# A change to a kernel

A Trainium2 kernel in Tile. Each change is traced through the code before it is run; then its result is given, and at the end why.

## The inputs

From the reference program:

~~~python
D_MODEL = 1024
BATCH = 1
SEQ = 256
DEPTH = 2
HEAD_DIM = 64
D_MIX = D_MODEL
N_HEADS_A = 4
N_HEADS_B = 4
N_HEADS_C = D_MIX // HEAD_DIM - N_HEADS_A - N_HEADS_B
ROPE_DIM = HEAD_DIM // 4
ROPE_THETA = 500000.0
MOBA_BLOCK = 256
MOBA_TOPK = 3
DSA_TOPK = 256
IDX_HEADS = 8
IDX_DIM = 64
Q_BLOCK = 128
D_FF = 2816
N_MOD = 9
RMS_EPS = 1e-6
NEG = -1e30
SPLIT_SIZES = (N_HEADS_A * HEAD_DIM, N_HEADS_A * HEAD_DIM, N_HEADS_A * HEAD_DIM,
               N_HEADS_B * HEAD_DIM, N_HEADS_B * HEAD_DIM, N_HEADS_B * HEAD_DIM,
               IDX_HEADS * IDX_DIM, IDX_DIM, IDX_HEADS,
               N_HEADS_C * HEAD_DIM, N_HEADS_C * HEAD_DIM, N_HEADS_C * HEAD_DIM)
D_IN = sum(SPLIT_SIZES)
DEPTH_2 = 4
N_MIXERS = 3
N_A = (DEPTH_2 + 2) // 3
N_B = (DEPTH_2 + 1) // 3
N_C = DEPTH_2 // 3
EPS = 1e-6
CONV_W = 4
N_MEM = 256
M_D_INNER = 2 * D_MODEL
M_HEAD_DIM = 64
M_HEADS = M_D_INNER // M_HEAD_DIM
M_GROUPS = 8
M_STATE = 128
M_IN = M_D_INNER + M_CONV_DIM + M_HEADS
def setup_inputs(seed=0):
    out = dict(first_inputs(seed))
    for name, value in second_inputs(seed + 1).items():
        if name != "x":
            out[name + "_2"] = value
    return out
def setup_inputs(seed=0):
    import zlib
    import numpy as np
    out = dict(_drawn_inputs(seed))
    spreads = {}
    factors = {'qk_g': 8.0,
     'out_g': 3.321,
     'ln_xattn_2': 8.0,
     'ln_mem_2': 8.0,
     'ln_ffn_2': 2.743,
     'm_conv_b_2': 6.522,
     'm_d_2': 4.96,
     'm_norm_w_2': 3.453,
     'h_lower_bounds_2': 8.0,
     'h_norm_w_2': 7.475,
     'g_a_log_2': 2.693,
     'g_norm_w_2': 8.0,
     'f_conv_b_2': 8.0}
    for name, (base, spread) in spreads.items():
        noise = np.random.default_rng([zlib.crc32(name.encode()), seed]).standard_normal(out[name].shape)
        drawn = base * np.exp(spread * noise) if base else spread * noise
        out[name] = __import__('jax').numpy.asarray(drawn.astype(out[name].dtype))
    for name, factor in factors.items():
        out[name] = (out[name] * factor).astype(out[name].dtype)
    return out
~~~

## The kernel

This version passes the check below. Parts that the changes do not touch are left out, as marked.

~~~python
from contextlib import ExitStack, contextmanager
import numpy as np
import concourse.bass as bass
import concourse.tile as tile
from concourse import mybir
F32 = mybir.dt.float32
F32R = mybir.dt.float32r
BF16 = mybir.dt.bfloat16
AF = mybir.ActivationFunctionType
OP = mybir.AluOpType
AX = mybir.AxisListType
PSUM = bass.MemoryType.PSUM
P = 128
T = 256
D = 1024
KC = D // P
FF = 2816
# ... lines 18 to 20 left out
BIG = -1e30
# ... lines 22 to 141 left out
class Normed:
    def __init__(self, net, e, sums, cols=False, out=None):
        self.net, self.e, self.sums, self.cols, self.out, self.r, self.then = net, e, sums, cols, out, None, None
    def finish(self):
        self.r = self.net.rstd(self.sums, self.cols, self.out)
        if self.then is not None:
            self.then()
class Net:
# ... lines 150 to 156 left out
        self.hp = pool("act", 1)
        self.tp = None
        self.ps = pool("ps", 2, space=PSUM)
        self.dp = pool("dram", 1, space=bass.MemoryType.DRAM)
        self.side = []
        self.pieces, self.share, self.first, self.r0 = 2, 0, False, None
# ... lines 163 to 168 left out
        before = self.tp
# ... lines 170 to 173 left out
    def name(self, s):
        self.n += 1
        return f"{s}{self.n}"
    def t(self, shape, tag, dtype=F32, bufs=None, pool=None):
        pool = pool or self.tp
        k = {} if bufs is None else {"bufs": bufs}
        return pool.tile(list(shape), dtype, tag=tag, name=self.name(tag), **k)
    def bank(self, tag, bufs):
        return self.ps.tile([P, 512], F32, tag=tag, name=self.name(tag), bufs=bufs)
    def acc_bank(self):
        return self.bank("acc", 4)
    def up_bank(self):
        return self.bank("up", 2)
    def ms_bank(self):
        return self.bank("ms", 2)
    def col(self, name, k=0, w=1):
        o = COFF[name] + k
        return self.cols[:, o : o + w]
    def split(self, src, hi, lo, engine=None):
        a = self.nc.scalar.activation(hi, src, AF.Copy)
        return a, (engine or self.nc.vector).tensor_tensor(lo, src, hi.bitcast(F32), op=OP.subtract)
    def slab(self, src, n=2048):
# ... lines 196 to 211 left out
    def up_slab(self, src):
        h, l = self.slab(src)
        return h.rearrange("p (k n) -> p k n", k=KC), l.rearrange("p (k n) -> p k n", k=KC)
    def down_slab(self, src):
        h, l = self.slab(src)
        return h.rearrange("p (k n) -> p k n", k=2), l.rearrange("p (k n) -> p k n", k=2)
    def mm(self, out, lhsT, rhs, start, stop):
        self.link(self.nc.tensor.matmul(out, lhsT=lhsT, rhs=rhs, start=start, stop=stop, skip_group_check=True))
# ... lines 220 to 224 left out
    def chained(self):
        before, self.chain = self.chain, True
        yield
        self.chain = before
# ... lines 229 to 232 left out
    def transpose(self, out, src, n=P):
        self.link(self.nc.tensor.transpose(out, src, self.ident[:n, :n]))
    def rsqrt(self, out, src, scale):
        self.act(out, src, AF.Ln, bias=self.eps, scale=scale)
        self.act(out, out, AF.Exp, scale=-0.5)
# ... lines 238 to 240 left out
        nc.vector.tensor_scalar(v, src, scale, EPS, op0=OP.mult, op1=OP.add)
# ... lines 242 to 252 left out
    def act(self, out, src, func, **k):
        name = "silu_and_others" if func == AF.Silu else "natural_log_exp_and_others"
        if name != self.table:
            self.loaded = self.nc.scalar.preload_act_table_set(name)
            for ins in self.used:
                self.after(self.loaded, ins)
            self.table, self.used = name, []
        self.used.append(self.after(self.nc.scalar.activation(out, src, func, **k), self.loaded))
    def silu(self, out, src, bias=0.0):
        self.act(out, src, AF.Silu, bias=bias)
# ... lines 263 to 277 left out
    def start_consts(self):
        nc, c = self.nc, self.cp
        self.ones = c.tile([P, P], F32, name="ones")
# ... lines 281 to 305 left out
        nc.vector.tensor_tensor(t, self.upper, self.ident, op=OP.subtract)
        nc.vector.tensor_scalar(self.causb, t, BIG, None, op0=OP.mult)
# ... lines 308 to 310 left out
        nc.vector.tensor_scalar(self.strictb, t, BIG, None, op0=OP.mult)
# ... lines 312 to 327 left out
        self.pieces = 2
# ... lines 329 to 390 left out
    def rstd(self, parts, cols=False, r=None):
        n = T + 2 if cols else T
        ss = self.ms_bank()[:, :n]
# ... lines 394 to 402 left out
    def parts_of(self, x, gain, eh, el, sums=True):
# ... lines 404 to 445 left out
    def scale(self, out, ps, r):
        n = out.shape[1]
        self.nc.vector.tensor_tensor(
            out, ps.rearrange("p (b t) -> p b t", b=n), r[:, :T].unsqueeze(1).to_broadcast([P, n, T]), op=OP.mult
        )
    def project(self, src, n, tag, bufs=2, bank=None):
        w = self.up_slab(src)
        ps = (bank or self.up_bank)()
        self.up_pair([ps[:, :T], ps[:, T:]], w, n)
        y = self.t([P, 2, T], tag, bufs=bufs)
        self.scale(y, ps, n.r)
        return y
    def accs(self):
        b = [self.acc_bank() for _ in range(4)]
        return [b[n // 2][:, (n % 2) * T : (n % 2 + 1) * T] for n in range(8)]
    def down_step(self, acc, w, j, g, first, last, banks=range(4)):
        for n in [2 * b + k for b in banks for k in range(2)]:
            c = slice(n * P, (n + 1) * P)
            self.mm3(acc[n], (w[0][:, j, c], w[1][:, j, c]), g, first and n % 2 == 0, last)
    def down_pair(self, acc, w, g, first, last):
        for banks in [range(b, b + 1) for b in range(4)] if last else [range(4)]:
            for j in range(2):
                self.down_step(acc, w, j, g(j), first and j == 0, last and j == 1, banks)
    def up_block(self, out, w, j, h, first, last=True):
        c = slice(j * P, (j + 1) * P)
        for k in range(KC):
            self.mm3(out, (w[0][:, k, c], w[1][:, k, c]), (h[0][:, k], h[1][:, k]), first and k == 0, last and k == KC - 1)
    def up_pair(self, out, w, n):
        if n.r is not None:
            for j in range(2):
                self.up_block(out[j], w, j, n.e, j == 0 or out[0].shape[-1] > T)
            return
        for high in (True, False):
            for k in range(KC):
                for j in range(2):
                    c = slice(j * P, (j + 1) * P)
                    if high:
                        self.mm(out[j], w[0][:, k, c], n.e[0][:, k], k == 0 and (j == 0 or out[0].shape[-1] > T), False)
                        self.mm(out[j], w[1][:, k, c], n.e[0][:, k], False, False)
                    else:
                        self.mm(out[j], w[0][:, k, c], n.e[1][:, k], False, k == KC - 1)
                if not high and k == 3:
                    with self.chained():
                        n.finish()
# ... lines 490 to 494 left out
    def residual(self, acc, gate=None):
        for n in range(8):
            if gate is None:
                self.nc.vector.tensor_tensor(self.x[:, n], acc[n], self.x[:, n], op=OP.add)
            else:
                self.nc.vector.scalar_tensor_tensor(
                    self.x[:, n], acc[n], gate[:, n : n + 1], self.x[:, n], op0=OP.mult, op1=OP.add
                )
    def glu(self, part, down, side):
        ns = FF // 256
# ... lines 505 to 508 left out
        for s in range(ns):
# ... lines 510 to 513 left out
            if s == 0:
                acc = self.accs()
# ... lines 516 to 521 left out
    def swiglu(self, l, i):
# ... lines 523 to 525 left out
        def part(s, g):
            s1 = self.t([P, 2, T], "s1")
            if s == 0:
                ps = [self.acc_bank() for _ in range(4)]
                for k, x in enumerate((w1, w3)):
                    w = self.up_slab(x[0])
                    self.up_pair([b[:, : T + 2] for b in ps[2 * k : 2 * k + 2]], w, e)
                self.early_done()
                y = self.t([P, 4, T], "gsc", bufs=1)
                c = self.t([P, 4], "gsh", bufs=1)
                for j in range(4):
                    self.scale(y[:, j : j + 1], ps[j][:, :T], e.r)
                    nc.vector.tensor_copy(c[:, j : j + 1], ps[j][:, T : T + 1])
                for j in range(2):
                    self.silu(s1[:, j], y[:, j], c[:, j : j + 1])
                    nc.vector.scalar_tensor_tensor(
                        g[:, j], y[:, 2 + j], c[:, 2 + j : 3 + j], s1[:, j], op0=OP.add, op1=OP.mult
                    )
                return
            ps = []
            for x in (w1, w3):
                w = self.up_slab(x[s])
                ps.append(self.up_bank())
                self.up_block(ps[-1][:, :T], w, 0, h, True)
                self.up_block(ps[-1][:, T:], w, 1, h, False)
            ps = [x.rearrange("p (b t) -> p b t", b=2) for x in ps]
            self.silu(s1, ps[0])
            nc.vector.tensor_tensor(g, ps[1], s1, op=OP.mult)
        acc = self.glu(part, a["w2"][l, i], lambda s: self.run_side(1 + s % 2))
# ... lines 555 to 558 left out
        ps = [self.up_bank()[:, :n] for _ in range(2)]
# ... lines 560 to 570 left out
    def rotate(self, q, t=None):
# ... lines 572 to 576 left out
        bc = lambda a, b: ro[:, :, a:b].unsqueeze(2).to_broadcast([P, z, n, b - a])
# ... lines 578 to 584 left out
        ps = self.up_bank()
        self.proj_pair(ps, self.up_slab(self.a["wtok"][l, n]), h)
        self.nc.scalar.activation(out, ps.rearrange("p (t n) -> p t n", t=2), AF.Copy)
    def qk_heads(self, l, n, k, h, dst):
# ... lines 589 to 591 left out
        sq = self.t([P, 2, T], "qsq", bufs=1)
        nc.gpsimd.tensor_tensor(sq, q, q, op=OP.mult)
        ss = self.t([P, 8], "qss")
# ... lines 595 to 599 left out
        nc.vector.tensor_tensor(q8, q8, r.unsqueeze(2).to_broadcast([P, 8, 64]), op=OP.mult)
# ... lines 601 to 608 left out
    def indexer(self, l, h):
# ... lines 610 to 613 left out
        for part in range(2):
# ... lines 615 to 637 left out
        for j in range(8):
# ... lines 639 to 644 left out
            for t, s in enumerate((slice(0, 128), slice(128, 384))):
                if j == 0:
                    nc.vector.tensor_scalar(sc[:, s], r[:, s], wi[:, t, j : j + 1], None, op0=OP.mult)
                else:
                    nc.vector.scalar_tensor_tensor(
                        sc[:, s], r[:, s], wi[:, t, j : j + 1], sc[:, s], op0=OP.mult, op1=OP.add
                    )
        bias = self.t([P, 384], "selb", BF16, bufs=1)
        for t, s in enumerate((slice(0, 128), slice(128, 384))):
            n = s.stop - s.start
            v = sc[:, s]
            nc.gpsimd.affine_select(
                v, v, pattern=[[-1, n]], compare_op=OP.is_ge, fill=BIG, base=t * P, channel_multiplier=1
# ... lines 658 to 662 left out
            nc.vector.tensor_scalar(bias[:, s], v, -2e38, BIG, op0=OP.is_gt, op1=OP.mult)
            nc.gpsimd.affine_select(
                bias[:, s], bias[:, s], pattern=[[-1, n]], compare_op=OP.is_ge, fill=BIG, base=t * P, channel_multiplier=1
            )
        return bias
    def softmax_head(self, qk, j, v, out, bias=None):
# ... lines 669 to 671 left out
        s = self.acc_bank()
        self.mm(s[:, 0:128], qk[o, p, 0:128], qk[o, 2 + p, 0:128], True, False)
        self.mm(s[:, 128:384], qk[o, p, 128:256], qk[o, 2 + p, :], False, False)
        if bias is None:
            self.mm(s[:, 0:128], self.identb, self.causb, False, True)
            self.mm(s[:, 256:384], self.identb, self.causb, False, True)
        else:
            self.mm(s[:, 0:384], self.identb, bias, False, True)
        m = self.t([P, 2], "smx")
        halves = (slice(0, 128), slice(128, 384))
        for t in range(2):
            nc.vector.tensor_reduce(m[:, t : t + 1], s[:, halves[t]], axis=AX.X, op=OP.max)
# ... lines 684 to 687 left out
        for t in range(2):
            self.act(
                e[:, halves[t]], s[:, halves[t]], AF.Exp, bias=nm[:, t : t + 1], scale=0.125, accum_out=l[:, t : t + 1]
# ... lines 691 to 693 left out
        for t in range(2):
            nc.vector.tensor_scalar(e[:, halves[t]], e[:, halves[t]], r[:, t : t + 1], None, op0=OP.mult)
# ... lines 696 to 702 left out
    def stick_head(self, q, k, v, out):
        nc = self.nc
        z = self.acc_bank()
# ... lines 706 to 712 left out
        self.act(e, e, AF.Exp, scale=-1.0)
        self.act(e, e, AF.Ln, bias=self.one, scale=1.0)
        sp = self.t([P, 384], "stp")
        nc.vector.scalar_tensor_tensor(sp, zz, 0.0, e, op0=OP.max, op1=OP.add)
# ... lines 717 to 720 left out
        self.act(a, zz, AF.Exp)
        self.mm(out, v[:, 0], a[:, 0:256], True, False)
        self.mm(out[:, 128:256], v[:, 1], a[:, 256:384], False, True)
    def head_norm(self, bank, l, p, oh, ol):
        nc = self.nc
        ps = bank[:, :T]
        sq = self.t([P, 2, T], "nsq", pool=self.hp, bufs=2)[:, 0]
        nc.scalar.activation(sq, ps, AF.Square)
        ss = bank[:, T:]
        self.mm(ss, self.block64, sq, False, True)
        r = self.t([P, T], "rstd", pool=self.hp, bufs=2)
        self.rsqrt(r, ss, 1.0 / 64)
        y = self.t([P, T], "hy", pool=self.hp, bufs=2)
        nc.vector.scalar_tensor_tensor(y, ps, self.col("out_g", l * 8 + p), r, op0=OP.mult, op1=OP.mult)
        self.split(y, oh[:, p], ol[:, p])
    def attention(self, l):
# ... lines 737 to 739 left out
        for p in range(2):
            w = self.up_slab(a["wqkc"][l, p])
            q = self.t([P, 2, T], "qkc")
            c = self.t([P, 2], "qkcs")
            ps = [self.acc_bank() for _ in range(2)]
            self.up_pair([b[:, : T + 2] for b in ps], w, e)
            for j in range(2):
                self.scale(q[:, j : j + 1], ps[j][:, :T], e.r)
                nc.vector.tensor_copy(c[:, j : j + 1], ps[j][:, T : T + 1])
                nc.gpsimd.tensor_scalar(q[:, j], q[:, j], c[:, j : j + 1], (0.125, 1.0)[j], op0=OP.add, op1=OP.mult)
            qkc.append(q)
# ... lines 751 to 753 left out
    def attention_heads(self, l, h, qkc):
# ... lines 755 to 757 left out
        bias = self.indexer(l, h)
        vc = self.t([P, 2, 512], "vc", bufs=1)
        for z in range(2):
# ... lines 761 to 769 left out
            for p in range(2):
                o = self.ms_bank()
                for j in range(2):
                    hd = 2 * p + j
                    self.softmax_head(
                        qk, hd, v[:, :, hd * 64 : hd * 64 + 64], o[64 * j : 64 * j + 64, :T], bias if z else None
                    )
                self.head_norm(o, l, 2 * z + p, oh, ol)
        for p in range(4):
            if p < 2:
                q = qkc[p]
            else:
                w = self.up_slab(a["wqkc"][l, p])
                qk = self.up_bank()
                self.up_block(qk[:, :T], w, 0, h, True)
                self.up_block(qk[:, T:], w, 1, h, False)
                q = self.t([P, 2, T], "qkd")
                nc.scalar.activation(q[:, 0], qk[:, :T], AF.Copy, scale=0.125)
                nc.scalar.activation(q[:, 1], qk[:, T:], AF.Copy)
            o = self.ms_bank()
            for j in range(2):
                hd = 2 * p + j
                r = slice(64 * j, 64 * j + 64)
                self.stick_head(q[r, 0], q[r, 1], vc[:, :, hd * 64 : hd * 64 + 64], o[r, :T])
            self.head_norm(o, l, 4 + p, oh, ol)
            self.run_side(2)
        self.out_proj(a["wout"][l], oh, ol, 4, self.mod_gate(l, 1, 1.0))
    def mem_load(self):
        m = self.t([P, KC, T], "mem", bufs=1)
        src = self.a["memT"].rearrange("p (k t) -> p k t", k=KC)
        for k in range(0, KC, 2):
            self.nc.sync.dma_start(m[:, k : k + 2], src[:, k : k + 2])
        return m
    def kv(self, i, m=None):
        nc, a = self.nc, self.a
        e = [self.t([P, KC, T], "m" + k, F32R, bufs=b) for k, b in (("h", 2), ("l", 1))]
        m = self.mem_load() if m is None else m
        n = Normed(self, e, self.parts_of(m, self.col("ln_mem", 8 * i, 8), *e, self.memr is None), True, self.memr_tile)
        n.r = self.memr
        for s in range(4):
            w = self.up_slab(a["xk"][i, s])
            ps = self.up_bank()
            self.up_pair([ps[:, :T], ps[:, T:]], w, n)
            self.memr = r = n.r
            k = self.t([P, 2, T], "kvo")
            self.scale(k, ps, r)
            nc.sync.dma_start(self.keys[i][:, s * 512 : (s + 1) * 512], k.rearrange("p b t -> p (b t)"))
            yield
        for s in range(4):
            ps = self.up_bank()
            self.proj_pair(ps, self.up_slab(a["xv"][i, s]), e)
            v = self.t([P, 2, T], "kvo")
            for t in range(2):
                nc.scalar.activation(v[:, t], ps[:, t * T : (t + 1) * T], AF.Copy, scale=r[:, T + t : T + t + 1])
# ... lines 824 to 835 left out
    def cross(self, i):
# ... lines 837 to 841 left out
        n = self.norm(self.col("ln_xattn", 8 * i, 8))
        oh = self.t([P, 8, T], "xoh", F32R, bufs=1)
        ol = self.t([P, 8, T], "xol", F32R, bufs=1)
        self.pieces = 4
        with self.chained():
            heads = [self.cross_head(hd, kT, v, n, a["xq"][i, hd], oh, ol) for hd in range(4)]
            def go(*hs):
                for h in hs:
                    next(heads[h], None)
            go(0, 0, 1, 1, 0, 2, 2, 0, 1, 3, 0, 3, 1, 2)
            acc = self.accs()
            w = [self.down_slab(a["xo"][i, s]) for s in range(2)]
            def down(s, j):
                self.down_step(acc, w[s], j, (oh[:, 2 * s + j], ol[:, 2 * s + j]), s == 0 and j == 0, False)
# ... lines 856 to 863 left out
            w.append(self.down_slab(a["xo"][i, 2]))
# ... lines 865 to 867 left out
            w = self.down_slab(a["xo"][i, 3])
            self.down_pair(acc, w, lambda j: (oh[:, 6 + j], ol[:, 6 + j]), False, True)
            self.residual(acc)
        self.pieces = 2
    def cross_head(self, hd, kT, v, n, src, oh, ol):
        nc = self.nc
        kv = []
        for x, tag in ((kT[:, 2 * hd : 2 * hd + 2], "xk"), (v[:, :, hd * T : (hd + 1) * T], "xv")):
            hi, lo = (self.t([P, 2, T], tag + k, F32R) for k in "hl")
            nc.scalar.activation(hi, x, AF.Copy)
            nc.gpsimd.tensor_tensor(lo, x, hi.bitcast(F32), op=OP.subtract)
            kv.append((hi, lo))
        (kh, kl), (vh, vl) = kv
        w = self.up_slab(src)
        ps = self.up_bank()
        if n.r is None:
            self.up_pair([ps[:, :T], ps[:, T:]], w, n)
            yield
        else:
            self.up_block(ps[:, :T], w, 0, n.e, True)
            yield
            self.up_block(ps[:, T:], w, 1, n.e, False)
        q = self.t([P, 2, T], "xq")
        self.scale(q, ps, n.r)
        qh, ql = (self.t([P, 2, T], "xq" + k, F32R) for k in "hl")
        self.split(q, qh, ql)
        yield
        bank = (self.acc_bank if hd < 2 else self.up_bank)()
        s = bank.rearrange("p (t m) -> p t m", t=2)
        for t in range(2):
            c = slice(t * P, (t + 1) * P)
            for b in range(2):
                self.mm3(
                    s[:, t], (qh[:, b, c], ql[:, b, c]), (kh[:, b], kl[:, b]),
                    t == 0 and b == 0, b == 1,
                )
        m = self.t([P, 2], "smx")
        nc.vector.tensor_reduce(m, s, axis=AX.X, op=OP.max)
        nm = self.t([P, 2], "snm")
        nc.vector.tensor_scalar(nm, m, -0.0625, None, op0=OP.mult)
        e = self.t([P, 2, T], "xe")
        l = self.t([P, 2], "sml")
        for t in range(2):
            self.act(e[:, t], s[:, t], AF.Exp, bias=nm[:, t : t + 1], scale=0.0625, accum_out=l[:, t : t + 1])
        r = self.t([P, 2], "smr")
        nc.vector.reciprocal(r, l)
        nc.vector.tensor_tensor(e, e, r.unsqueeze(2).to_broadcast([P, 2, T]), op=OP.mult)
        yield
        for mb in range(2):
            for t in range(2):
                k = (2 * mb + t) * P
                self.transpose(bank[:, k : k + P], e[:, t, mb * P : (mb + 1) * P])
        ph, pl = (self.t([P, 2, T], "xp" + k, F32R) for k in "hl")
        self.split(bank.rearrange("p (m t) -> p m t", m=2), ph, pl)
        yield
        o = self.ms_bank()
        for b in range(2):
            c = slice(b * P, (b + 1) * P)
            for mb in range(2):
                self.mm3(
                    o[:, b * T : (b + 1) * T], (vh[:, mb, c], vl[:, mb, c]), (ph[:, mb], pl[:, mb]),
                    b == 0 and mb == 0, mb == 1,
                )
        k = slice(2 * hd, 2 * hd + 2)
        self.split(o.rearrange("p (b t) -> p b t", b=2), oh[:, k], ol[:, k])
    def softplus(self, out, v, bias, n, tag):
        nc = self.nc
        e = self.t([P, T], tag)[:n]
        nc.scalar.activation(out, v, AF.Identity, bias=bias)
        nc.scalar.activation(e, out, AF.Abs)
        self.act(e, e, AF.Exp, scale=-1.0)
        self.act(e, e, AF.Ln, bias=self.one[:n])
        nc.vector.scalar_tensor_tensor(out, out, 0.0, e, op0=OP.max, op1=OP.add)
# ... lines 941 to 951 stand in the diff
        self.softplus(dd[:32], dt, self.col("m_dt_bias", ia)[:32], 32, "mspe")
# ... lines 953 to 1049 stand in the diff
                o = yp[64 * j : 64 * j + 64, b * T : (b + 1) * T]
                self.mm(o, xd[:, 0, k], ms[k][:, 0:256], b == 0, False)
# ... lines 1052 to 1076 stand in the diff
        lbs = self.col("h_lb", 0, 32).rearrange("p (l n) -> p l n", l=DEPTH2)
        mx = self.t([P, 8], "lbm", bufs=1)
        nc.vector.tensor_tensor(mx, lbs[:, 0], lbs[:, 1], op=OP.max)
        for l in range(2, DEPTH2):
            nc.vector.tensor_tensor(mx, mx, lbs[:, l], op=OP.max)
        le = self.t([P, DEPTH2, 8], "lbe", bufs=1)
        nc.vector.tensor_tensor(le, lbs, mx.unsqueeze(1).to_broadcast([P, DEPTH2, 8]), op=OP.subtract)
        self.act(le, le, AF.Exp)
        den = self.t([P, 8], "lbd", bufs=1)
        nc.vector.tensor_reduce(den, le.rearrange("p l n -> p n l"), axis=AX.X, op=OP.add)
        nc.vector.reciprocal(den, den)
        lb = self.t([P, 8], "lb", bufs=1)
        nc.vector.tensor_reduce(lb, le[:, 1 : i + 1].rearrange("p l n -> p n l"), axis=AX.X, op=OP.add)
        nc.vector.tensor_tensor(lb, lb, den, op=OP.mult)
        ln1 = self.t([P, 8], "lbn", bufs=1)
        self.act(ln1, lb, AF.Ln, bias=self.one, scale=-1.0)
        zeroed = self.t([P, 4, 512], "hz", bufs=1)
        nc.gpsimd.memset(zeroed, 0.0)
        yh = self.t([P, 8, T], "hyh", F32R, bufs=1)
        yl = self.t([P, 8, T], "hyl", F32R, bufs=1)
        self.pieces, self.share = 4, 1
        with self.chained():
            pairs = [self.hgrn_pair(p, n, lb, ln1, zeroed, yh, yl) for p in range(4)]
            turns = {}
            for p in range(4):
                for k in (3, 4, 6, 7, 8, 10, 11):
                    turns.setdefault(8 * p + k, []).append(pairs[p])
            acc = w = None
            for k in range(40):
                if k < 32:
                    next(pairs[k // 8])
                else:
                    s, j = divmod(k - 32, 2)
                    if k == 32:
                        acc = self.accs()
                    if j == 0:
                        w = self.down_slab(a["hout"][0, s])
                    if s < 3:
                        self.down_step(acc, w, j, (yh[:, 2 * s + j], yl[:, 2 * s + j]), k == 32, False)
                    elif j:
                        self.down_pair(acc, w, lambda j: (yh[:, 2 * s + j], yl[:, 2 * s + j]), False, True)
                for g in turns.get(k, []):
                    next(g)
            self.residual(acc)
        self.pieces, self.share = 2, 0
    def hgrn_project(self, src, n, tag, bufs):
        w = self.up_slab(src)
        ps = self.up_bank()
        if n.r is None:
            self.up_pair([ps[:, :T], ps[:, T:]], w, n)
            yield
        else:
            self.up_block(ps[:, :T], w, 0, n.e, True)
            yield
            self.up_block(ps[:, T:], w, 1, n.e, False)
        y = self.t([P, 2, T], tag, bufs=bufs)
        self.scale(y, ps, n.r)
        return y.rearrange("p b t -> p (b t)")
    def hgrn_pair(self, p, n, lb, ln1, zeroed, yh, yl):
        nc, a = self.nc, self.a
        src = lambda k: a["hin"][0, 4 * p + k]
        f = yield from self.hgrn_project(src(0), n, "hf", 1)
        e = self.t([P, 512], "he", bufs=1)
        self.act(e, f, AF.Exp, scale=-1.0)
        nc.vector.tensor_scalar(e, e, 1e35, 0.0, op0=OP.min, op1=OP.max)
        n1, n2 = self.t([P, 512], "hn1", bufs=1), self.t([P, 512], "hn2", bufs=1)
        for j in range(2):
            s = slice(j * T, (j + 1) * T)
            self.act(n1[:, s], e[:, s], AF.Ln, bias=self.one, scale=lb[:, 2 * p + j : 2 * p + j + 1])
        self.act(n2, e, AF.Ln, bias=self.one)
# ... lines 1147 to 1150 left out
        qc = yield from self.hgrn_project(src(1), n, "hqc", 2)
        yield
        tr = self.ms_bank()
# ... lines 1154 to 1158 left out
        gs = self.hgrn_project(src(2), n, "hg", 2)
        next(gs)
        yield
        gc = self.acc_bank()
# ... lines 1163 to 1166 left out
        self.act(e1, gc, AF.Exp)
# ... lines 1168 to 1173 left out
        nc.vector.tensor_tensor(r, r, n4[:, :, 1:4, 0], op=OP.add)
        self.act(r, r, AF.Exp)
        kc = self.t([P, 512], "hkc", bufs=1)
        for j in range(2):
            s = slice(j * T, (j + 1) * T)
            self.act(kc[:, s], u[:, s], AF.Exp, bias=ln1[:, 2 * p + j : 2 * p + j + 1])
        yield
        try:
            next(gs)
        except StopIteration as x:
            gs = x.value
        self.silu(qc, qc)
        self.silu(gs, gs)
        nc.vector.scalar_tensor_tensor(qc, qc, 128**-0.5, e1, op0=OP.mult, op1=OP.mult)
        yield
        w = self.up_slab(src(3))
        ps = self.up_bank()
        self.proj_half(ps, w, n.e, 0)
        yield
        tr = self.ms_bank()
# ... lines 1194 to 1205 left out
        for t in range(2):
            nc.scalar.activation(v[:, t], ps[:, t * T : (t + 1) * T], AF.Copy, scale=n.r[:, T + t : T + t + 1])
        yield
        am = (self.acc_bank if p < 3 else self.up_bank)()
# ... lines 1210 to 1214 left out
        mask = self.tri64.bitcast(mybir.dt.uint32)
        for b in range(4):
            nc.vector.copy_predicated(att[:, b // 2, b % 2], mask, am[:, b * P : (b + 1) * P])
        yield
        ups = [(self.acc_bank if p < 3 else self.ms_bank)() for _ in range(2)]
# ... lines 1220 to 1224 left out
        o = (self.acc_bank if p < 3 else self.up_bank)()
# ... lines 1226 to 1232 left out
        for c in range(3):
            s = self.t([P, 2, P], "hs", bufs=3)
            rb = r[:, :, c : c + 1].to_broadcast([P, 2, P])
            if c == 0:
                nc.vector.tensor_tensor(s, up[c], rb, op=OP.mult)
            else:
                nc.vector.tensor_tensor(s, up[c], st[-1], op=OP.add)
                nc.vector.tensor_tensor(s, s, rb, op=OP.mult)
            st.append(s)
# ... lines 1242 to 1246 left out
        sq = self.t([P, 2, T], "nsq", pool=self.hp, bufs=2).rearrange("p b t -> p (b t)")
        nc.scalar.activation(sq, o, AF.Square)
        yield
        ss = self.ms_bank()
        self.mm(ss, self.ones, sq, True, True)
        rs = self.t([P, 512], "hrs", bufs=1)
        self.rsqrt(rs, ss, 1.0 / P)
        y = rs
        nc.vector.scalar_tensor_tensor(y, o, self.col("h_norm_w"), rs, op0=OP.mult, op1=OP.mult)
        nc.gpsimd.tensor_tensor(y, y, gs, op=OP.mult)
        k = slice(2 * p, 2 * p + 2)
        self.split(y.rearrange("p (h t) -> p h t", h=2), yh[:, k], yl[:, k])
        yield
    def gdn(self, i):
        nc, a = self.nc, self.a
        h = self.norm(self.col("ln_mix", 8 * i, 8))
        d = {
# ... lines 1264 to 1268 left out
            "rec": self.dp.tile([8, P, 8, P], F32, name="grec"),
        }
        self.pieces = 4
        with self.chained(), self.phase("gvalues"):
# ... lines 1273 to 1277 left out
            with self.phase("gkeys"):
                self.share = 1
                gates = self.gdn_gates(h, d)
                turns = {1: [gates], 4: [gates], 5: [gates]}
                for n in range(0, 8, 2):
                    for k, g in ((6, n), (6, n + 1), (8, n), (9, n + 1)):
                        turns.setdefault(2 * n + k, []).append(keys[g])
                for k in range(22):
                    next(half)
                    for g in turns.get(k, []):
                        next(g, None)
            self.share = 3
            with self.phase("gsolve"):
                for k, _ in enumerate(self.gdn_solve(d)):
                    if k % 2:
                        next(half)
                for _ in range(6):
                    next(half)
            self.share = 1
            with self.phase("gcombine"):
                pool = self.tp
                groups = [self.gdn_combine(d, q, pool) for q in range(8)]
                for _ in range(5):
                    for q in groups[:4]:
                        next(q)
                    next(half, None)
                for _ in half:
                    pass
                with self.phase("gheads"):
                    acc, w, y = None, None, {}
                    heads = [self.gdn_head(n, vt, z, d, y) for n in range(16)]
                    for k in range(39):
                        for n in range(max(0, (k - 4) // 2), min(15, k // 2) + 1):
                            next(heads[n], None)
                        if k < 5:
                            for q in groups[4:]:
                                next(q)
                        if k >= 7:
                            n, q = divmod(k - 7, 2)
                            if k == 7:
                                acc = self.accs()
                            if q == 0 and n % 2 == 0:
                                w = self.down_slab(a["gout"][0, n // 2])
                            self.down_step(acc, w, n % 2, y[n], n == 0, n == 15, range(2 * q, 2 * q + 2))
                    self.residual(acc)
        self.pieces, self.share = 2, 0
    def gdn_halves(self, keys, values):
        turned = []
        for g in (keys, values):
            for n in range(0, len(g), 2):
                a, b = g[n : n + 2]
                next(a)
                yield
                next(a)
                yield
                next(b)
                for x in turned:
                    next(x, None)
                yield
                next(b)
                next(a)
                next(b)
                turned = [a, b] if g is values else []
                yield
        for x in turned:
            next(x, None)
        yield
    def gdn_project(self, src, h):
        w = self.up_slab(src)
        ps = self.up_bank()
        if h.r is None:
            self.up_pair([ps[:, :T], ps[:, T:]], w, h)
            yield
        else:
            self.up_block(ps[:, :T], w, 0, h.e, True)
            yield
            self.up_block(ps[:, T:], w, 1, h.e, False)
        y = self.t([P, 2, T], "gpr", pool=self.gp)
        self.scale(y, ps, h.r)
        return y
    def gdn_gates(self, h, d):
        nc = self.nc
        w = [x.rearrange("p (k n) -> p k n", k=KC) for x in self.slab(self.a["gab"][0], KC * P)]
        ps = self.up_bank()[:, :T]
        self.up_block(ps, w, 0, h.e, True)
# ... lines 1363 to 1366 left out
        nc.scalar.activation(g, g, AF.Identity, bias=self.col("g_dt_bias")[32:48])
        nc.scalar.activation(e, g, AF.Abs)
        self.act(e, e, AF.Exp, scale=-1.0)
        self.act(e, e, AF.Ln, bias=self.one[32:48])
# ... lines 1371 to 1385 left out
        sm = self.ms_bank()
# ... lines 1387 to 1391 left out
    def gdn_key(self, n, h, d):
# ... lines 1393 to 1399 left out
        sq = self.t([P, 2, T], "nsq", pool=self.hp, bufs=2)
        nc.scalar.activation(sq, y, AF.Square)
        yield
        ss = self.ms_bank()
# ... lines 1404 to 1412 left out
        hd = slice(2 * n, 2 * n + 2)
# ... lines 1414 to 1424 left out
        dp = self.acc_bank()
# ... lines 1426 to 1434 left out
        dc = self.t([P, 2, 2, P], "gdc", bufs=1)
# ... lines 1436 to 1476 left out
    def gdn_combine(self, d, q, pool):
# ... lines 1478 to 1483 left out
        at = self.t([P, 4, P], "gat", bufs=4, pool=pool)
# ... lines 1485 to 1532 left out
    def gdn_head(self, n, vts, zs, d, out):
# ... lines 1534 to 1544 left out
        o, ss = b[:, :T], b[:, T:]
# ... lines 1546 to 1565 left out
        sq = self.t([P, 2, T], "nsq", pool=self.hp, bufs=2)[:, 0]
# ... lines 1567 to 1576 left out
    def conv(self, ps, name, k0, width, nblk, blk, out, bias=None):
        nc = self.nc
        w = lambda j: self.col(name, k0 + j * nblk + blk)
        if bias is None:
            nc.scalar.activation(out, ps, AF.Copy, scale=w(width - 1))
        else:
            nc.scalar.activation(out, ps, AF.Identity, bias=bias, scale=w(width - 1))
        for j in range(1, width):
            nc.vector.scalar_tensor_tensor(
                out[:, j:], ps[:, : T - j], w(width - 1 - j), out[:, j:], op0=OP.mult, op1=OP.add
            )
    def conv_glu(self, i, more=False):
        a = self.a
        n = self.norm(self.col("ln_ffn", 8 * i, 8))
        def part(s, g):
            gate = self.project(a["fg"][i, s], n, "fgs")
            up = self.project(a["fu"][i, s], n, "fus")
            s1 = self.t([P, 2, T], "s1")
            for j in range(2):
                blk = 2 * s + j
                self.conv(gate[:, j], "f_conv_w", i * 66, 3, 22, blk, s1[:, j], self.col("f_conv_b", i * 22 + blk))
            self.silu(s1, s1)
            self.nc.vector.tensor_tensor(g, up, s1, op=OP.mult)
# ... lines 1600 to 1676 left out
~~~

## The check

Each version is built for the chip and then run in the instruction-level simulator with its race detector on. The run must end, and the outputs must be finite and agree with the reference within bounds. A version can fail by a data race, a semaphore race, a deadlock, NaN or inf, wrong values, a read of memory that it has not written, or a refusal by the build. The simulator fills memory that was never written with NaN and refuses most reads of bytes that still belong to an earlier tile. Tile gives a tile its slot at its first write; tiles of one tag take their slots in the order in which the code first writes them, while other ready work may be reordered; a deadlock over slots is found when the kernel is built. The race detector takes semaphore waits and drains, with what follows from them, as order. Queue order serves between TensorE's matmuls and transposes, except in the row-tile case below; on another engine it does not order a compute instruction's write after an earlier compute instruction's read, whatever the distance. It also counts as data races, when nothing orders them, two engines on one PSUM bank and 32-partition quadrant, reads included; two matmuls from different row tiles of one tiling mode into one bank and quadrant; and two Pool instructions in which different Q7 cores both read or both write the same 16 partitions, the cores being counted from each operand's start partition. A wait on an engine's compute instruction covers its earlier compute instructions. Most reads of SBUF or PSUM bytes last written under another tensor's name are refused, padding included.

## Change 1, to the kernel above

~~~diff
--- before.py
+++ after.py
@@ -941,11 +941,49 @@
     def mamba(self, i):
         nc, a, ia = self.nc, self.a, i // 3
         n = self.norm(self.col("ln_mix", 8 * i, 8))
+        d = {
+            "dt": self.t([P, 2, 64], "mdk", bufs=1),
+            "ns": self.t([P, 2, 32], "mns", bufs=1),
+            "sums": self.dp.tile([32, T], F32, name=self.name("mad")),
+            "mask": self.t([P, 3, P], "mmask", bufs=1),
+            "yh": self.t([P, 16, T], "myh", F32R, bufs=1),
+            "yl": self.t([P, 16, T], "myl", F32R, bufs=1),
+        }
+        for k, m in enumerate((self.upper, self.ones, self.upper)):
+            nc.gpsimd.tensor_copy(d["mask"][:, k], m)
+        self.pieces, self.share = 4, 1
+        with self.chained():
+            groups = [self.mamba_group(ia, g, n, d) for g in range(8)]
+            steps = self.mamba_steps(ia, n, d)
+            turns = {1: [steps], 2: [steps], 3: [steps]}
+            for g in range(8):
+                for k in (7, 9, 10, 13):
+                    turns.setdefault(6 * g + k, []).append(groups[g])
+            acc = w = None
+            for k in range(64):
+                if k < 48:
+                    next(groups[k // 6])
+                else:
+                    s, j = divmod(k - 48, 2)
+                    part = lambda j: (d["yh"][:, 2 * s + j], d["yl"][:, 2 * s + j])
+                    if k == 48:
+                        acc = self.accs()
+                    if j == 0:
+                        w = self.down_slab(a["mout"][ia, s])
+                    if s < 7:
+                        self.down_step(acc, w, j, part(j), k == 48, False)
+                    elif j:
+                        self.down_pair(acc, w, part, False, True)
+                for g in turns.get(k, []):
+                    next(g, None)
+            self.residual(acc)
+        self.pieces, self.share = 2, 0
+    def mamba_steps(self, ia, n, d):
+        nc, a = self.nc, self.a
         w = self.slab(a["mdt"][ia], KC * P)
         w = [v.rearrange("p (k n) -> p k n", k=KC) for v in w]
         ps = self.up_bank()[:, :T]
         self.up_block(ps, w, 0, n.e, True)
-        n.finish()
         dd = self.t([64, T], "mdd", bufs=1)
         dt = self.t([32, T], "mdt", bufs=1)
         nc.vector.tensor_tensor(dt, ps[:32], n.r[:32, :T], op=OP.mult)
@@ -953,97 +991,92 @@
         na = self.t([P, 1], "mna", bufs=1)[:32]
         self.act(na, self.col("m_a_log", ia)[:32], AF.Exp)
         nc.vector.tensor_scalar(dd[32:], dd[:32], na, -1.0, op0=OP.mult, op1=OP.mult)
+        yield
         tr = self.ms_bank()
         for t in range(2):
             self.transpose(tr[:, 64 * t : 64 * t + 64], dd[:, t * P : (t + 1) * P], 64)
-        dk = self.t([P, 2, 64], "mdk", bufs=1)
+        dk = d["dt"]
         nc.vector.tensor_copy(dk, tr[:, :128].rearrange("p (t c) -> p t c", t=2))
+        yield
         sm = self.ms_bank()
         tri = (self.lstrict, self.upper)
         for t in range(2):
             self.mm(sm[:, 32 * t : 32 * t + 32], tri[t], dk[:, t, 32:], t == 0, True)
         for t in range(2):
             self.mm(sm[:32, 128 + P * t : 256 + P * t], dk[:, t, 32:], tri[t], False, True)
-        ns = self.t([P, 2, 32], "mns", bufs=1)
-        nc.vector.tensor_copy(ns[:, 0], sm[:, 0:32])
-        nc.vector.tensor_scalar(ns[:, 1], sm[:, 32:64], -1.0, None, op0=OP.mult)
+        nc.vector.tensor_copy(d["ns"][:, 0], sm[:, 0:32])
+        nc.vector.tensor_scalar(d["ns"][:, 1], sm[:, 32:64], -1.0, None, op0=OP.mult)
         at = self.t([32, T], "mat", bufs=1)
         nc.vector.tensor_scalar(at[:, :P], sm[:32, 128:256], -1.0, None, op0=OP.mult)
         nc.vector.tensor_copy(at[:, P:], sm[:32, 256:384])
-        ad = self.dp.tile([32, T], F32, name=self.name("mad"))
-        nc.sync.dma_start(ad, at)
-        mask = self.t([P, 3, P], "mmask", bufs=1)
-        for k, m in enumerate((self.upper, self.ones, self.upper)):
-            nc.gpsimd.tensor_copy(mask[:, k], m)
-        yh = self.t([P, 16, T], "myh", F32R, bufs=1)
-        yl = self.t([P, 16, T], "myl", F32R, bufs=1)
-        mask = mask.rearrange("p a t -> p (a t)")
-        v = [self.mamba_project(ia, 0, k, n) for k in range(3)]
-        tail = None
-        with self.chained():
-            for g in range(8):
-                u = []
-                steps = self.mamba_group(ia, g, v, tail, dk, ns, ad, mask, yh, yl)
-                for k in range(3):
-                    if g < 7:
-                        u.append(self.mamba_project(ia, g + 1, k, n))
-                    r = next(steps)
-                v, tail = u, r
-        tail()
-        self.out_proj(a["mout"][ia], yh, yl, 8)
+        nc.sync.dma_start(d["sums"], at)
+        yield
     def out_proj(self, w, gh, gl, n, gate=None):
         acc = self.accs()
         for s in range(n):
             ws = self.down_slab(w[s])
             self.down_pair(acc, ws, lambda j: (gh[:, 2 * s + j], gl[:, 2 * s + j]), s == 0, s == n - 1)
         self.residual(acc, gate)
-    def mamba_project(self, ia, g, k, n):
-        y = self.project(self.a["min"][ia, 3 * g + k], n, ("mps", "mps", "mz")[k], bank=(self.up_bank, self.acc_bank)[k % 2])
-        if k == 2:
-            return y
-        blks = ((2 * g, 2 * g + 1), (16 + g, 24 + g))[k]
-        v, y = y, self.t([P, 2, T], ("mx", "mbc")[k])
-        for b in range(2):
-            self.conv(
-                v[:, b], "m_conv_w", ia * 128, 4, 32, blks[b], y[:, b], self.col("m_conv_b", ia * 32 + blks[b])
-            )
+    def halves(self, src, n, tag, bufs, bank=None):
+        w = self.up_slab(src)
+        ps = (bank or self.up_bank)()
+        if n.r is None:
+            self.up_pair([ps[:, :T], ps[:, T:]], w, n)
+            yield
+        else:
+            self.up_block(ps[:, :T], w, 0, n.e, True)
+            yield
+            self.up_block(ps[:, T:], w, 1, n.e, False)
+        y = self.t([P, 2, T], tag, bufs=bufs)
+        self.scale(y, ps, n.r)
         return y
-    def mamba_group(self, ia, g, v, tail, dk, ns, ad, mask, yh, yl):
-        nc = self.nc
-        x, bc, z = v
-        d = self.t([P, 4, T], "mbd")
-        nc.sync.dma_start(d, ad[4 * g : 4 * g + 4].unsqueeze(0).to_broadcast([P, 4, T]))
-        for y in v:
+    def mamba_group(self, ia, g, n, d):
+        nc = self.nc
+        src = lambda k: self.a["min"][ia, 3 * g + k]
+        col = lambda name, k, w=1: self.col(name, ia * {"m_conv_b": 32}.get(name, 16) + k, w)
+        v = []
+        for s, blks in enumerate(((2 * g, 2 * g + 1), (16 + g, 24 + g))):
+            ps = yield from self.halves(src(s), n, "mps", 2, (self.up_bank, self.acc_bank)[s])
+            y = self.t([P, 2, T], ("mx", "mbc")[s])
+            for b in range(2):
+                self.conv(ps[:, b], "m_conv_w", ia * 128, 4, 32, blks[b], y[:, b], col("m_conv_b", blks[b]))
+            v.append(y)
+            yield
+        x, bc = v
+        z = yield from self.halves(src(2), n, "mz", 2)
+        for y in (x, bc, z):
             self.silu(y, y)
+        dc = self.t([P, 4, T], "mbd")
+        nc.sync.dma_start(dc, d["sums"][4 * g : 4 * g + 4].unsqueeze(0).to_broadcast([P, 4, T]))
+        ms = []
+        for k in range(4):
+            hd = 4 * g + k
+            m = self.t([P, 384], "mm", bufs=4)
+            self.act(m[:, :T], dc[:, k], AF.Exp, bias=d["ns"][:, 0, hd : hd + 1])
+            self.act(m[:, T:], dc[:, k, P:], AF.Exp, bias=d["ns"][:, 1, hd : hd + 1])
+            ms.append(m)
+        yield
         tr = self.ms_bank()
         for t in range(2):
             for b in range(2):
                 k = t * 256 + b * P
                 self.transpose(tr[:, k : k + P], x[:, b, t * P : (t + 1) * P])
+        cb = self.ms_bank()
+        self.mm(cb[:, 0:256], bc[:, 0, 0:P], bc[:, 1], True, True)
+        self.mm(cb[:, 256:384], bc[:, 0, P:], bc[:, 1, P:], False, True)
         xd = self.t([P, 2, 4, 64], "mxd")
         nc.vector.tensor_tensor(
             xd, tr.rearrange("p (t h d) -> p t h d", t=2, h=4),
-            dk[:, :, 4 * g : 4 * g + 4].unsqueeze(3).to_broadcast([P, 2, 4, 64]), op=OP.mult,
+            d["dt"][:, :, 4 * g : 4 * g + 4].unsqueeze(3).to_broadcast([P, 2, 4, 64]), op=OP.mult,
         )
-        cb = self.ms_bank()
-        self.mm(cb[:, 0:256], bc[:, 0, 0:P], bc[:, 1], True, True)
-        self.mm(cb[:, 256:384], bc[:, 0, P:], bc[:, 1, P:], False, True)
+        nc.gpsimd.tensor_tensor(x, x, col("m_d", 2 * g, 2).unsqueeze(2).to_broadcast([P, 2, T]), op=OP.mult)
         cbs = self.t([P, 384], "mcb")
-        nc.vector.tensor_tensor(cbs, cb[:, 0:384], mask, op=OP.mult)
-        if tail is not None:
-            tail()
+        nc.vector.tensor_tensor(cbs, cb[:, 0:384], d["mask"].rearrange("p a t -> p (a t)"), op=OP.mult)
+        for m in ms:
+            nc.vector.scalar_tensor_tensor(m, m, 1.0, cbs, op0=OP.min, op1=OP.mult)
+        yield
         y = self.t([P, 2, T], "my")
-        yp = self.acc_bank()
-        ms = []
-        for k in range(4):
-            hd = 4 * g + k
-            m = self.t([P, 384], "mm", bufs=4)
-            nc.vector.tensor_scalar(m[:, :T], d[:, k], ns[:, 0, hd : hd + 1], 0.0, op0=OP.add, op1=OP.min)
-            nc.vector.tensor_scalar(m[:, T:], d[:, k, P:], ns[:, 1, hd : hd + 1], 0.0, op0=OP.add, op1=OP.min)
-            self.act(m, m, AF.Exp)
-            nc.vector.tensor_tensor(m, m, cbs, op=OP.mult)
-            ms.append(m)
-        yield
+        yp = (self.acc_bank if g < 7 else self.up_bank)()
         for b in range(2):
             for j in range(2):
                 k = 2 * b + j
@@ -1052,25 +1085,22 @@
                 self.mm(o[:, P:], xd[:, 1, k], ms[k][:, 256:384], False, True)
             if b == 0:
                 yield
-        nc.vector.tensor_tensor(x, x, self.col("m_d", ia * 16 + 2 * g, 2).unsqueeze(2).to_broadcast([P, 2, T]), op=OP.mult)
         nc.vector.tensor_tensor(y, yp.rearrange("p (b t) -> p b t", b=2), x, op=OP.add)
         nc.gpsimd.tensor_tensor(y, y, z, op=OP.mult)
         sq = self.t([P, 2, T], "nsq", pool=self.hp, bufs=2)
         nc.scalar.activation(sq, y, AF.Square)
         nc.gpsimd.tensor_tensor(sq[:, 0], sq[:, 0], sq[:, 1], op=OP.add)
-        def finish():
-            ss = self.ms_bank()[:, :T]
-            self.mm(ss, self.ones, sq[:, 0], True, True)
-            r = self.t([P, T], "rstd", pool=self.hp, bufs=2)
-            self.rsqrt(r, ss, 1.0 / 256)
-            for b in range(2):
-                f = self.t([P, T], "hy", pool=self.hp, bufs=2)
-                k = 2 * g + b
-                nc.vector.scalar_tensor_tensor(
-                    f, y[:, b], self.col("m_norm_w", ia * 16 + k), r, op0=OP.mult, op1=OP.mult
-                )
-                self.split(f, yh[:, k], yl[:, k])
-        yield finish
+        yield
+        ss = self.ms_bank()[:, :T]
+        self.mm(ss, self.ones, sq[:, 0], True, True)
+        r = self.t([P, T], "rstd", pool=self.hp, bufs=2)
+        self.rsqrt(r, ss, 1.0 / 256)
+        for b in range(2):
+            f = self.t([P, T], "hy", pool=self.hp, bufs=2)
+            k = 2 * g + b
+            nc.vector.scalar_tensor_tensor(f, y[:, b], col("m_norm_w", k), r, op0=OP.mult, op1=OP.mult)
+            self.split(f, d["yh"][:, k], d["yl"][:, k])
+        yield
     def hgrn(self, i):
         nc, a = self.nc, self.a
         n = self.norm(self.col("ln_mix", 8 * i, 8), True)
~~~

### Trace

**1. Hunks.**
- Hunk 1: `mamba` builds a dict `d` (`mdk`, `mns`, DRAM `mad`, `mmask`, `myh`, `myl`) and runs 64 trips under `chained()`, with `pieces, share = 4, 1`. It drives eight `mamba_group` generators and `mamba_steps`. The output projection moves inline onto `accs()`. The explicit `n.finish()` is removed.
- Hunk 2: yields are added in `mamba_steps`, and `halves` replaces `mamba_project`. The decay becomes `Exp` with a bias, followed by `min 1.0`, times `cbs`. The `m_d` multiply moves to GpSimd. `yp` uses "up" for g = 7.
- Hunk 3: `finish` is inlined, with yields.

**2. Segments of a group.** Each `next` runs one segment.
- S1: first half of x.
- S2: second half, scale, conv.
- S3 and S4: the same for bc, on an "acc" bank.
- S5: first half of z.
- S6: second half, silus, `dc`, Exps.
- S7: transposes, `cb`, `xd`, `cbs`.
- S8: `yp`, b = 0.
- S9: b = 1, `y`, `sq`.
- S10: norm and split.

S1–S6 run at k = 6g..6g+5, and S7–S10 at 6g+7, +9, +10, +13. That makes ten segments for ten calls. For g = 7 the late ones fall at 49, 51, 52 and 55.

**3. Is `n.r` set without the removed `n.finish()`?** At k = 0, `halves` sees `n.r is None` and calls `up_pair`, which runs `n.finish()` at `not high and k == 3`. After the yield, the if-branch falls through to `self.scale`. `mamba_steps` first runs at k = 1 and reads `n.r[:32, :T]` after that.

Can `n.r` lose its slot? The "rstd" tag has two slots. S10 of group 0 (k = 13) already takes one while `n.r` is read until k = 47. The old code likewise ran `finish` of several groups while `n.r` was live. If `n.r` holds one "rstd" slot, the S10 tiles are short-lived and cycle through the other. The allocation in `rstd` is left out.

**4. Readers of `d`.** The steps segments run at k = 1, 2 and 3. `d["dt"]` is written at k = 2, and `d["ns"]` and `d["sums"]` at k = 3. The first reads come at k = 5 (S6, `sums` and `ns`) and k = 7 (`dt`). The mask is written before the loop. `sums` is a pool tile, so the store and the broadcast load are tracked as before.

**5. Down projection against the split.** Trip k = 48+2s+j reads `yh[:, 2s+j]`, which is index k−48. Group g writes indices 2g and 2g+1 at k = 6g+13.
- Group 5 writes 10 and 11 at k = 43.
- Group 6 writes 12 and 13 at k = 49, and they are read at 60 and 61.
- Group 7 writes 14 and 15 at k = 55, and they are read at 63 by `down_pair`.

Every read follows its write. `first` is true only at k = 48, where `first and n % 2 == 0` starts each bank once.

**6. "acc" slots (4).** The bc bank lives from 6g+2 to 6g+3, and `yp` from 6g+9 to 6g+10. Group 6's `yp` is released at k = 46 and group 7's bc bank at 45. All four are therefore free for `accs()` at k = 48. Group 7's `yp` at k = 51 takes "up", whose last user (z, k = 46–47) is done. The line `(self.acc_bank if g < 7 else self.up_bank)()` closes that cycle.

**7. "up" and "ms" slots (2 each).** At k = 0–1, group 0's bank is scaled before steps takes the second one. After the `ss` that `n.finish()` takes at k = 0, "ms" sees steps' `tr` (k = 2) and `sm` (k = 3), then `tr` and `cb` together in S7, and `ss` in S10. At k = 13 the turns list holds group 0's S10 and then group 1's S7. `ss` is read by `rsqrt` on ScalarE without needing later TensorE work, so `cb` gets its slot. `xd` frees `tr` independently of `cb`.

**8. SBUF tags.**
- `mm` (4 slots): group g writes at 6g+5 and last reads at 6g+10, and the next group writes at 6g+11.
- `mx`: written at 6g+1 and read until 6g+10, and group g+2 writes at 6g+13. Two slots suffice.
- `mz`: lives from 6g+5 to 6g+10.
- `my`: lives from 6g+10 to 6g+13.
- `nsq`: lives from 6g+10 to 6g+13.

The default `bufs` of `self.tp` is left out. The tags and shapes match the old ones, so SBUF use does not change outside `slab`, which is also left out.

**9. Operands.** The helper `col` multiplies by 32 for `m_conv_b` and by 16 otherwise, matching the old offsets. The GpSimd multiply touches only SBUF `x` and `cols`, all starting at partition 0. It comes after the transposes of `x` in program order, so `xd` still sees unscaled x. The next Pool instructions use the same partition mapping. `scalar_tensor_tensor(m, m, 1.0, cbs)` has both inputs at partition 0.

**10. The decay arithmetic.** The old code clamped first: `op0=OP.add, op1=OP.min` with 0.0, then `Exp`. The new code runs `self.act(m[:, :T], dc[:, k], AF.Exp, bias=...)` unclamped. Is the argument bounded?

Take a = −exp(a_log)·dt ≤ 0, with `upper` as the inclusive triangle and `lstrict` as its strict complement.
- `ns[:, 0]` at key s is the sum of a over r > s in block 0, which is ≤ 0.
- `at[:, :P]` at query t is minus the sum over r > t, which is ≥ 0.
- Their sum for t ≥ s is the sum over (s, t], which is ≤ 0.
- For t < s the sum is positive: the sum of |a| over (t, s], up to 127 terms.
- The second block gives cum[t] − cum[s], which is also positive for t < s.

fp32 `exp` overflows near 88.7, so a mean |a| above 0.70 per token overflows at the far corner.

**11. Does it overflow?** The draws of `m_a_log` and `m_dt_bias` are left out, and neither appears in `factors`. dt is softplus of the bias plus a projection of the normed input. For scale, a head with exp(a_log) = 16 needs a mean dt of only 0.044, and one with 8 needs 0.088. Among 32 heads, at least one such head is likely, so +inf probably lands in `m` at k = 5.

**12. What follows the overflow?** The next instruction on `m` computes `min(m, 1.0) * cbs`. min(+inf, 1) is 1, and `cbs` there is a finite `cb` times mask 0, giving 0. No inf·0 is formed, because the clamp precedes the product. Where there is no overflow, exp(min(x, 0)) equals min(exp(x), 1). The outputs therefore stay finite and correct.

The passing `hgrn_pair` has `self.act(e, f, AF.Exp, scale=-1.0)` followed by `min 1e35`. That line anticipates an overflow, but an overflow there needs f < −88 and probably does not occur. It is no evidence on how a transient inf is treated. The Trainium skill does not say.

**13. Weighing.** The schedule, slots, PSUM starts and write-before-read orders all close in steps 2–9. The remaining hazard is the unclamped `Exp`. It probably writes +inf into an `mm` tile in group 0 or a later group, and VectorE then reads that tile. `op0=OP.min` removes the inf before any output, and the stated check asks for finite outputs. A non-finite value on the way is also a listed failure, however, and the overflow needs only a modest decay rate in one head. The forecast is inf on the way, with a pass close behind if the decay sums stay under 88 or the transient is tolerated.

Verdict before the run: it produces NaN or inf (chance of passing: 45 in 100).

### Result

The version produced NaN or inf.

~~~text
NonfiniteError: dt.float32@mbd1722_14468_set:[[1024, 128], [1, 256]]_acted has 99 nonfinite elements, 0.3021240234375%
~~~

## Trying a fix

Step 10 found it. The message's `mbd` pattern of 256 columns over 128 partitions is `dc[:, k]`, read by the first unclamped `Exp`; 99 of its 32768 results are not finite. The check stops there, before `min` 1.0. The argument has to be clamped before both Exps.

~~~diff
--- before.py
+++ after.py
@@ -1053,6 +1053,7 @@
             hd = 4 * g + k
             m = self.t([P, 384], "mm", bufs=4)
-            self.act(m[:, :T], dc[:, k], AF.Exp, bias=d["ns"][:, 0, hd : hd + 1])
-            self.act(m[:, T:], dc[:, k, P:], AF.Exp, bias=d["ns"][:, 1, hd : hd + 1])
+            nc.vector.tensor_scalar(m[:, :T], dc[:, k], d["ns"][:, 0, hd : hd + 1], 0.0, op0=OP.add, op1=OP.min)
+            nc.vector.tensor_scalar(m[:, T:], dc[:, k, P:], d["ns"][:, 1, hd : hd + 1], 0.0, op0=OP.add, op1=OP.min)
+            self.act(m, m, AF.Exp)
             ms.append(m)
         yield
~~~

With the argument at most 0, every `Exp` result lies between 0 and 1, in both blocks and all heads. The later `min` with 1.0 then changes nothing, and the new schedule stays. No tile or space is added; `m` is still first written in S6, now by VectorE. The remaining risk is a second fault that the early stop hid, such as a race in the interleaved groups. Chance of passing: 88 in 100.

The patched version passed the check.

The run confirms that clamping before `Exp` removes the non-finite result, and that the new schedule passes; it was not run on a chip. The clamp in the second block had no run of its own. "has to be clamped" is too strong: masking the argument with `BIG` before `Exp` would also bound it. The patch cures the fault but gives up the bias add inside `Exp`. The later `min` with 1.0 is now redundant. `hgrn_pair` also clamps after its `Exp`, and would need the same mend if `f` fell below about -88.

## Why change 1 failed

The rule comes from the message: a non-finite activation result stops the run, whatever a later `op0=OP.min` would make of it. Before the change, `op0=OP.add, op1=OP.min` with 0.0 bounded the argument ahead of `Exp`, masked positions included.

Likely only the checker objects: by the code, min(inf, 1.0) times a zero in `cbs` is 0 (not run). The Trainium skill, "ScalarE activation tables: per-element evaluation and per-set limits", sends inputs at or above the high threshold to a high saturation cubic.

The trace in hindsight. Step 10 decided it, and its 88.7 / 127 = 0.70 holds. It assumed the left-out `lstrict` and `upper`.

Step 4 is false in "The first reads come at k = 5 (S6, `sums` and `ns`) and k = 7 (`dt`)": `dk[:, t, 32:]` is read at k = 3, still after the write at k = 2.

Step 11 guessed at unprinted draws; overflow is confirmed, k = 5 is not. Step 12's doubt is settled for the check: a transient inf stops the run. Steps 3 and 8 rested on left-out `rstd`, `bufs` and `slab`; the patched version keeps that schedule and passes.

To carry over. When a change moves a clamp or causal mask from before an `Exp` to after it, bound the argument on the masked positions too, unless it is known to stay below the overflow point of about 88.7 there. A transient inf there stops the simulator even if a later `min` would remove it.
